# A change to a kernel

A Trainium2 kernel in raw Bass. Each change is traced through the code before it is run; then its result is given, and at the end why.

## The inputs

From the reference program:

~~~python
D_MODEL = 2048
BATCH = 1
SEQ = 512
DEPTH = 2
N_MIXERS = 4
MIX_WIDTH = D_MODEL
GROUP_WIDTH = MIX_WIDTH // N_MIXERS
HEAD_DIM = 128
N_HEADS = GROUP_WIDTH // HEAD_DIM
GLA_DK = HEAD_DIM // 2
GLA_DV = HEAD_DIM
GLA_RANK = 16
GLA_GATE_NORM = 16.0
GLA_CHUNK = 64
SWA_KV_HEADS = N_HEADS // 2
SWA_WINDOW = 128
DIFF_DQK = HEAD_DIM // 2
DIFF_BLOCK = 128
GDN_CONV = 4
GDN_CHUNK = 64
NORM_EPS = 1e-6
PROJ_SIZES = (
    N_HEADS * GLA_DK, N_HEADS * GLA_DK, N_HEADS * GLA_DV, GLA_RANK, GROUP_WIDTH,
    N_HEADS * HEAD_DIM, SWA_KV_HEADS * HEAD_DIM, SWA_KV_HEADS * HEAD_DIM, GROUP_WIDTH,
    N_HEADS * 2 * DIFF_DQK, N_HEADS * 2 * DIFF_DQK, N_HEADS * HEAD_DIM, GROUP_WIDTH,
    3 * GROUP_WIDTH, N_HEADS, N_HEADS, GROUP_WIDTH,
)
PROJ_WIDTH = 7192
kernel_name = "hybrid_parallel_heads_gla_swa_diff_gdn"
_drawn_inputs = setup_inputs
def setup_inputs(seed: int = 0) -> dict:
    key = jax.random.key(seed)
    ks = jax.random.split(key, 20)
    f32 = jnp.float32
    nrm = lambda k, shape: jax.random.normal(k, shape, f32)
    dt = jnp.exp(jax.random.uniform(ks[17], (DEPTH, N_HEADS), f32) * (math.log(0.1) - math.log(0.001)) + math.log(0.001))
    return {
        'x': nrm(ks[0], (BATCH, SEQ, D_MODEL)),
        'norm_g': 1.0 + 0.02 * nrm(ks[1], (DEPTH, D_MODEL)),
        'w_in': nrm(ks[2], (DEPTH, D_MODEL, PROJ_WIDTH)) * D_MODEL ** -0.5,
        'w_out': nrm(ks[3], (DEPTH, MIX_WIDTH, D_MODEL)) * MIX_WIDTH ** -0.5,
        'gla_w_lr2': nrm(ks[4], (DEPTH, GLA_RANK, N_HEADS * GLA_DK)) * GLA_RANK ** -0.5,
        'gla_b_lr2': 0.1 * nrm(ks[5], (DEPTH, N_HEADS * GLA_DK)),
        'gla_norm_g': 1.0 + 0.02 * nrm(ks[6], (DEPTH, GLA_DV)),
        'swa_q_norm_g': 1.0 + 0.02 * nrm(ks[7], (DEPTH, HEAD_DIM)),
        'swa_k_norm_g': 1.0 + 0.02 * nrm(ks[8], (DEPTH, HEAD_DIM)),
        'swa_sinks': nrm(ks[9], (DEPTH, N_HEADS)),
        'diff_q_norm_g': 1.0 + 0.02 * nrm(ks[10], (DEPTH, DIFF_DQK)),
        'diff_k_norm_g': 1.0 + 0.02 * nrm(ks[11], (DEPTH, DIFF_DQK)),
        'diff_lambda': 0.1 * nrm(ks[12], (DEPTH, 4, DIFF_DQK)),
        'diff_subln_g': 1.0 + 0.02 * nrm(ks[13], (DEPTH, HEAD_DIM)),
        'gdn_conv_w': nrm(ks[14], (DEPTH, GDN_CONV, 3 * GROUP_WIDTH)) * GDN_CONV ** -0.5,
        'gdn_A_log': jnp.log(jax.random.uniform(ks[15], (DEPTH, N_HEADS), f32, 1.0, 16.0)),
        'gdn_dt_bias': dt + jnp.log(-jnp.expm1(-dt)),
        'gdn_norm_g': 1.0 + 0.02 * nrm(ks[16], (DEPTH, HEAD_DIM)),
    }
def setup_inputs(seed=0):
    import zlib
    import numpy as np
    out = dict(_drawn_inputs(seed))
    spreads = {}
    factors = {'gla_b_lr2': 3.2,
     'gla_norm_g': 6.782,
     'swa_q_norm_g': 8.0,
     'swa_k_norm_g': 8.0,
     'diff_q_norm_g': 8.0,
     'diff_k_norm_g': 8.0,
     'diff_lambda': 4.35,
     'diff_subln_g': 8.0,
     'gdn_norm_g': 7.168,
     'swa_sinks': 64.0}
    for name, (base, spread) in spreads.items():
        noise = np.random.default_rng([zlib.crc32(name.encode()), seed]).standard_normal(out[name].shape)
        drawn = base * np.exp(spread * noise) if base else spread * noise
        out[name] = __import__('jax').numpy.asarray(drawn.astype(out[name].dtype))
    for name, factor in factors.items():
        out[name] = (out[name] * factor).astype(out[name].dtype)
    return out
~~~

## The kernel

This version passes the check below. Parts that the changes do not touch are left out, as marked.

~~~python
import math
from contextlib import ExitStack
import concourse.bass as bass
import numpy as np
from concourse import mybir
F32 = mybir.dt.float32
F32R = mybir.dt.float32r
U8 = mybir.dt.uint8
ALU = mybir.AluOpType
ACT = mybir.ActivationFunctionType
AX = mybir.AxisListType
P = 128
DEPTH, SEQ, D_MODEL = 2, 512, 2048
TILES = SEQ // P
KT = D_MODEL // P
GW = 512
HEADS, HD, DK = 4, 128, 64
CH = 64
# ... lines 19 to 25 left out
CHUNKS = ["dq", "dk", "dv", "dz", "bz", "az", "aq", "av", "bq", "bkv", "cq", "ck", "cv", "cz"]
GATES = ("dz", "az", "bz", "cz")
OUT_GROUPS = [3, 0, 1, 2]
IN_KTS = len(CHUNKS) * KT
OUT_KTS = TILES * 3 * HEADS
LAST_KTS = TILES * HEADS
LAYER_KTS = IN_KTS + OUT_KTS + LAST_KTS
PAIRS = LAYER_KTS // 2
RAW, HI, RING = 3, 3, 4
FIRST_HI = KT // 2
NSM = RANK + 2 * HEADS
SM = 32
SMALL_ROWS = P - 8
SLOT = dict(dq=4, dk=5, dv=8, dz=3, bz=4, az=5, aq=6, av=7, bq=11, bkv=9, cq=3, ck=11, cv=12, cz=5)
Y_TURNED = dict(dz=10, az=13)
QT_SLOT = 8
FIRST_SLOT, SLOTS = 3, 11
# ... lines 43 to 50 stand in the diff
NPR = 14 + 4 * DK
BLK = 32
SEEN = P + BLK
GAP = 9
class Steps:
    def __init__(self, sem, steps, before=0):
        self.sem, self.steps, self.before = sem, steps, before
        self.place = {s: i + 1 for i, s in enumerate(steps)}
# ... lines 59 to 73 left out
T = range(TILES)
# ... lines 75 to 98 left out
def gdn_dve():
    y = "y0 y1 y2 y3".split()
    out = ["0.kn", "1.kn"] + [f"{t}.dx{h}" for t in (0, 1) for h in H]
    for u in TWOS:
# ... lines 103 to 108 left out
        out += [f"u{u}.{x}{i}" for i in SUBST for x in ("row", "part", "sum")]
# ... lines 110 to 199 left out
def hybrid_trunk(nc, x, wstream, wsmall, pcol, prow, wlr, cf, masks, out, rows, hops):
    ctx = ExitStack()
    with ctx:
        def sb(name, shape, dt=F32):
            return ctx.enter_context(nc.sbuf_tensor(name, shape, dt))
        def sem(name):
            return ctx.enter_context(nc.semaphore(name))
        slots = sb("slots", [P, SLOTS, TILES, GW])
        actT_hi = sb("actT_hi", [P, KT, SEQ], F32R)
        actT_lo = sb("actT_lo", [P, KT, SEQ], F32R)
        w_raw = sb("w_raw", [P, RAW, 2, GW])
        w_hi = sb("w_hi", [P, HI, 2, GW], F32R)
        w_lo = sb("w_lo", [P, RING, GW], F32R)
        ws = sb("ws", [P, KT * SM])
        halves = sb("halves", [P, 2 * GW + P], F32R)
        zeros = sb("zeros", [P, 1])
        general = sb("general", [P, 2, GW])
        cf_sb = sb("cf_sb", [P, cf.shape[1]])
        mask_sb = sb("mask_sb", [P, masks.shape[1] + P], U8)
        pcol_all = sb("pcol_all", [P, DEPTH, NPC])
        prow_all = sb("prow_all", [P, DEPTH, 12])
        neg_lam = sb("neg_lam", [P, DEPTH])
# ... lines 222 to 234 left out
        xT = slots[:, XSLOT - FIRST_SLOT:XSLOT - FIRST_SLOT + 4].rearrange("p a b c -> p (a b) c")
        sq = slots[:, 11 - FIRST_SLOT:13 - FIRST_SLOT].rearrange("p a b c -> p (a b) c")
        sumsq = slot(10)[:, 0]
        sumsq_hi, sumsq_lo, ones_r = halves[:, 0:GW], halves[:, GW:2 * GW], halves[:, 2 * GW:]
# ... lines 239 to 253 left out
        def heads(ap):
            return ap.unsqueeze(1).broadcast_to([P, HEADS, 128])
        def cols(ap, n=128, parts=P):
            return ap.unsqueeze(2).broadcast_to([parts, ap.shape[1], n])
        acc = [ctx.enter_context(nc.psum_tensor(f"acc{i}", [P, GW], F32)) for i in range(4)]
# ... lines 259 to 264 stand in the diff
        U["QN"] = U["EI"] + (gen[1], unit(9, 1))
        U["SQ"] = slot(13)[:, 2:4].rearrange("p a (h c) -> p (a h) c", h=HEADS)
        two_tt = slot(13)[:, 0:2].rearrange("p a (h c) -> p (a h) c", h=HEADS)
        X2 = slot(13)[:, 2].rearrange("p (n r c) -> p n r c", n=4, r=2)
        X2_by_r = slot(13)[:, 2].rearrange("p (n r c) -> p r n c", n=4, r=2)
# ... lines 270 to 272 left out
        row_blk, part_blk = (mix[2 + i][:, 0:8 * BLK].rearrange("p (n c) -> p n c", n=8) for i in range(2))
# ... lines 274 to 277 left out
        end_y7 = mix[1][:, 0:256].rearrange("p (h c) -> p h c", h=HEADS)
        end_pt = mix[1][:, 256:512].rearrange("p (h c) -> p h c", h=HEADS)
# ... lines 280 to 286 left out
        V = dict(G=s12[:, 128:640].rearrange("p (m c) -> p m c", m=2), EB=s12[:, 640:896],
                 ENB=s13[:, 512:768], EBT=s12[:, 0:128].rearrange("p (j q c) -> p j q c", j=2, q=2),
                 QD=s13[:, 0:256], KI=s13[:, 256:512],
                 GH=halves[:, 0:GW].rearrange("p (m c) -> p m c", m=2),
                 GL=halves[:, GW:2 * GW].rearrange("p (m c) -> p m c", m=2), UPTO=halves[:, 2 * GW:],
                 QKT=(s12[:, 1536:2048], s12[:, 1024:1536]), GATE=unit(13, 3), SQO=gen[1], AT=gen[0],
# ... lines 293 to 296 left out
        W = dict(QT=slot(QT_SLOT), KT=s6[:, 0:1024].rearrange("p (g n) -> p g n", g=2), GATE=unit(6, 3),
# ... lines 298 to 303 left out
        Z = dict(S=((f10[0], f10[1]), (f10[2], f10[3])), WT=(unit(4, 0), unit(4, 1)), OS=unit(4, 2), SQO=unit(4, 3),
                 WTS=slot(4)[:, 0:2].rearrange("p a (n c) -> p (a n) c", c=P),
                 LONG_WTS=slot(9).rearrange("p a (n c) -> p (a n) c", c=P), LONG_S=(slot(10), slot(8)),
                 YT=s13[:, GW:4 * GW].rearrange("p (h n) -> p h n", h=HEADS),
# ... lines 308 to 310 left out
        sa, sb2, sc, sd, se = (stat[:, 32 + 4 * i:36 + 4 * i] for i in range(5))
        cden = stat[:, 52:60]
        lam_exp = stat[:, 88:88 + 2 * DEPTH]
        rsb_q, rsb_k = stat[:, 64:80], stat[:, 80:88]
        lam_sums = stat[:, 52:52 + 2 * DEPTH]
# ... lines 316 to 322 stand in the diff
        dve_passed, pe_passed = sem("dve_passed"), sem("pe_passed")
        hi_in = [sem(f"hi_in{i}") for i in range(HI)]
        hi_made, half_made = sem("hi_made"), sem("half_made")
        w_ready = sem("w_ready")
        ws_ready = sem("ws_ready")
# ... lines 328 to 330 left out
        kt_done = sem("kt_done")
        acc_ready, acc_free = sem("acc_ready"), sem("acc_free")
        xres_in, xout = [sem(f"xres_in{n}") for n in T], sem("xout")
# ... lines 334 to 336 left out
        N_ACC = len(CHUNKS) + 2 * TILES
        def kt_value(l, kt):
            return l * LAYER_KTS + (RING + kt + 1)
        def acc_free_value(l, q, b):
            return l * (4 * N_ACC) + (4 * q + b + 1)
        def acc_free_after(l, q, b):
            return l * (4 * N_ACC) + (4 * q + b + 5)
        def wait_acc(eng, l, q, b, last_kt):
            if b < 3:
                eng.wait_ge(acc_ready, l * (3 * N_ACC) + (3 * q + b + 1))
            else:
                eng.wait_ge(kt_done, kt_value(l, last_kt))
        def lay(prefix, *parts):
            return [f"{prefix}{p}" for p in parts]
        X_ACT = Steps(sem("x_act"), names("hi", range(4)) + names("sq", range(4)) +
                      [f"{s}{k}" for k in range(4, KT) for s in ("hi", "sq")])
        X_DVE = Steps(sem("x_dve"), [f"lo{k}" for k in range(6)] + ["pair0", "lo6", "g0"] + [f"lo{k}" for k in range(7, 10)] +
                      ["pair1", "four1", "g1", "lo10", "lo11"] + ["pair2"] + [f"lo{k}" for k in range(12, 16)] +
# ... lines 355 to 363 left out
        S_DVE = Steps(sem("setup_dve"), ["smT", "xr", "turned", "ba", "b1", "beta", "nbeta", "av", "sp",
# ... lines 365 to 390 left out
        def _(sp):
            def x_in(n):
                k = X_PIECES[n]
                k = slice(k.start, k.stop)
                sp.dma_start(xT[:, k], x.rearrange("(k p) n -> p k n", p=P)[:, k]).then_inc(xin[n], 16)
            def weights(i):
                if i >= RAW:
                    sp.wait_ge(w_ready, 2 * (i - RAW) + 2)
# ... lines 399 to 412 stand in the diff
                        weights(l * PAIRS + i)
                    if l == 0 and i in (RAW, RAW + 2):
                        x_in(EARLY_X + (i - RAW) // 2)
                    if i == RAW + 2:
                        sp.wait_ge(ws_ready, l + 1)
                        if l:
# ... lines 419 to 424 stand in the diff
            pool.memset(zeros[:, :], 0.0).then_inc(zeros_done, 1)
            def masks():
                pool.wait_ge(masks_in, 16)
                pool.wait_ge(consts_in, 16)
                pool.tensor_copy(mask_sb[:, 0:masks_n], slot(3).rearrange("p a b -> p (a b)")[:, 0:masks_n]) \
                    .then_inc(masks_done, 1)
                pool.tensor_copy(m_upto, upto).then_inc(masks_done, 1)
            def small_weights(l):
# ... lines 433 to 435 left out
                pool.tensor_tensor(each, each, pcol_all[:, l, 0:KT].unsqueeze(2).broadcast_to([P, KT, SM]), ALU.mult) \
                    .then_inc(ws_ready, 1)
            def high_halves(g):
                if g >= HI:
                    pool.wait_ge(kt_done, RING + 2 * (g - HI) + 2)
                pool.dma_start(w_hi[:, g % HI].rearrange("p a n -> p (a n)"),
                               wstream[g:g + 1].rearrange("a p n -> p (a n)")).then_inc(hi_in[g % HI], 16)
            for l in range(DEPTH):
                for i in range(PAIRS):
# ... lines 445 to 449 left out
                    follows = FIRST_HI <= g + 1 < DEPTH * PAIRS
                    dense_only = i < KT // 2 or i >= PAIRS - LAST_KTS // 2
# ... lines 452 to 454 left out
                    if g >= FIRST_HI:
                        pool.wait_ge(hi_in[g % HI], len(range(FIRST_HI + (g - FIRST_HI) % HI, g + 1, HI)) * 16)
                    for k in range(2):
                        n = 2 * g + k
                        if n < 2:
                            continue
                        if n == 2:
                            pool.wait_ge(w_ready, 2)
                        if g < FIRST_HI:
                            pool.wait_ge(hi_made, n + 1)
                        pool.wait_ge(kt_done, n + 1)
                        pool.tensor_tensor(w_lo[:, n % RING], w_raw[:, g % RAW, k], w_hi[:, g % HI, k].bitcast(F32),
                                           ALU.subtract).then_inc(w_ready, 1)
# ... lines 468 to 470 left out
        def _(pe):
            pe.sem_inc(kt_done, RING)
            pe.wait_ge(ones_done, 1)
            for _ in range(4):
                nc.tensor.matmul(mix[3][:, 0:256], smT[:, 0:P], smT[:, 0:256], start=True, stop=True)
# ... lines 476 to 482 stand in the diff
                pe.wait_ge(X_ACT.sem, X_ACT.at(0, f"hi{n}"))
                if n == 0:
                    pe.wait_ge(half_made, 1)
                for b in range(4):
                    if b == (2 if n == 0 else 0):
                        pe.wait_ge(hi_made, n + 1)
                    nc.tensor.matmul(acc[b][:, :], hi[:, cs[b]], actT_hi[:, n], start=(n == 0), stop=False)
                pe.wait_ge(X_DVE.sem, X_DVE.at(0, f"lo{n}"))
                for b in range(4):
                    nc.tensor.matmul(acc[b][:, :], hi[:, cs[b]], actT_lo[:, n], start=False, stop=False)
                pe.wait_ge(w_ready, n + 1)
                for b in range(4):
# ... lines 495 to 505 stand in the diff
                        ahead(k)
                    hi, lo = w_hi[:, n // 2 % HI, n % 2], w_lo[:, n % RING]
                    pe.wait_ge(w_ready, l * LAYER_KTS + (kt0 + k + 1))
                    for b in range(4):
                        if k == 0:
                            pe.wait_ge(acc_free, acc_free_value(l, q, b))
                        c = slice(b * P, b * P + P)
                        a = act_kt + k
                        if turned:
                            terms = [(hi[:, c], actT_hi[:, a]), (hi[:, c], actT_lo[:, a]), (lo[:, c], actT_hi[:, a])]
# ... lines 516 to 523 stand in the diff
                            last.then_inc(acc_ready, 1)
                        if mixer and b % 2 and k >= skip:
                            n = 2 * (k - skip) + b // 2 + 1
# ... lines 527 to 532 stand in the diff
                        pass
            def gdn(l):
                q, k, v = (slot(CONV[c]) for c in ("dq", "dk", "dv"))
                def quarters():
                    for x in range(2):
                        for g in range(2):
                            for j in range(2):
                                for r in range(2):
                                    n = 2 * x + g
                                    yield (x, n, 2 * g + r, slice(CH * j, CH * j + CH), j, slice(CH * r, CH * r + CH), r,
                                           slice(CH * n, CH * n + CH))
# ... lines 544 to 549 left out
                def products(t, bank, lhsT, rhs, step):
                    for h in H:
                        last = nc.tensor.matmul(mh[bank][:, h], lhsT[:, h], rhs[:, h], start=True, stop=True)
# ... lines 553 to 791 left out
                        last = nc.tensor.transpose(mh[2][:, h], Z["S"][h // 2][0][:, 256 * (h % 2):256 * (h % 2) + P],
                                                   ident)
# ... lines 794 to 834 left out
            def x_sums(l):
# ... lines 836 to 838 left out
                nc.tensor.matmul(mix[1][:, :], ones_r, sumsq_hi, start=True, stop=False)
                nc.tensor.matmul(mix[1][:, :], ones_r, sumsq_lo, start=False, stop=True) \
# ... lines 841 to 846 left out
            for l in range(DEPTH):
                def h_ready(k, l=l):
                    if l or k:
                        pe.wait_ge(X_DVE.sem, X_DVE.at(l, f"lo{k}"))
                project(l, 0, 0, KT, 0, turned=True, ahead=h_ready)
# ... lines 852 to 855 left out
                for k in range(0, KT, 4):
                    for i in range(4):
                        rows = slice(SM * i, SM * i + SM)
                        last = nc.tensor.matmul(mix[0][rows, :], ws[:, (k + i) * SM:(k + i) * SM + SM], xT[:, k + i],
                                                start=(k == 0), stop=(k + 4 == KT))
                last.then_inc(S_PE.sem, S_PE.one("small"))
                project(l, 1, KT, KT, 0, turned=True)
                def decay_ready(k, l=l):
                    if k == 8:
                        pe.wait_ge(S_DVE.sem, S_DVE.at(l, "gA"))
                        gl = glog[:, :, :].rearrange("p t h -> p (t h)")
                        last = nc.tensor.matmul(mix[2][0:TILES * HEADS, 0:P], gl, upto_all, start=True, stop=True)
                        last.then_inc(S_PE.sem, S_PE.one("dec"))
                project(l, 2, 2 * KT, KT, 0, turned=True, ahead=decay_ready)
                delta = gdn(l)
                project(l, 3, 3 * KT, KT, 0, mixer=delta, stages=GDN_STAGES["dz"], skip=8,
                        last_of=False)
                for t in T:
                    project(l, 4 + t, (4 + t) * KT, KT, 0, mixer=delta, stages=GDN_STAGES[CHUNKS[4 + t]],
                            last_of=t == TILES - 1)
                for t in T:
                    project(l, 8 + t, (8 + t) * KT, KT, 0, mixer=gla(l, t), stages=7, skip=1, spread=0.87)
                for i in range(2):
# ... lines 879 to 881 left out
                    project(l, 12 + i, (12 + i) * KT, KT, 0, mixer=both(), stages=(13, 13)[i], skip=(2, 0)[i],
                            spread=(0.95, 0.85)[i])
                for n in T:
# ... lines 885 to 888 left out
                            pe.wait_ge(S_DVE.sem, S_DVE.at(l, f"ylo{k}"))
                    project(l, 14 + n, IN_KTS + 12 * n, 12, 0, turned=True, ahead=y_ready, mixer=dif(l, TILES - 1 - n),
                            stages=(LONG_STAGES[3], LONG_STAGES[2], 9, 8)[n], skip=(2 if n == 0 else 0),
                            spread=(1.0, 0.8, 0.85, 0.6)[n])
                for n in T:
# ... lines 894 to 900 stand in the diff
            act.sem_inc(xout, 1)
            def take_out(l, c, banks=range(4)):
                q = CHUNKS.index(c)
                for b in banks:
                    wait_acc(act, l, q, b, q * KT + KT - 1)
                    r = xr_half[:, b:b + 1] if c in GATES else xr[:, b, 0:1]
                    nc.scalar.activation(slot(SLOT[c])[:, b], acc[b][:, :], ACT.Copy, scale=r) \
                        .then_inc(acc_free, 1)
# ... lines 909 to 913 left out
            def x_high(l, k):
                if l:
                    n, b = k // 4, k % 4
                    act.wait_ge(acc_free, acc_free_after(l - 1, 18 + n, b))
                    if k >= 12:
                        act.wait_ge(kt_done, kt_value(l - 1, LAYER_KTS - 1))
                elif k in [p.start for p in X_PIECES]:
                    act.wait_ge(xin[[p.start for p in X_PIECES].index(k)], 16)
                nc.scalar.activation(actT_hi[:, k], xT[:, k], ACT.Copy, scale=pcv(l, PC["norm"] + k)) \
                    .then_inc(X_ACT.sem, X_ACT.one(f"hi{k}"))
            def x_square(l, k):
                if k >= 8 and k % 4 == 0:
                    act.wait_ge(X_DVE.sem, X_DVE.at(l, f"g{k//4-2}"))
                nc.scalar.activation(sq[:, k % 8], xT[:, k], ACT.Square).then_inc(X_ACT.sem, X_ACT.one(f"sq{k}"))
            def x_split(l, k):
                x_high(l, k)
                for m in {0: (), 1: (), 2: (), 3: range(4)}.get(k, (k,)):
                    x_square(l, m)
            def x_scale(l):
                s = lambda step: (S_ACT.sem, S_ACT.one(step))
                act.wait_ge(S_PE.sem, S_PE.at(l, "rsum"))
                nc.scalar.activation(rrow, mix[1][:, :], ACT.Ln, bias=eps_t[:, :], scale=1.0 / D_MODEL) \
                    .then_inc(*s("lnr"))
# ... lines 937 to 942 stand in the diff
            def w_hi_first(g):
                if g:
                    act.wait_ge(raw_in[g % RAW], g // RAW * 16 + 16)
                if g >= HI:
                    act.wait_ge(kt_done, RING + 2 * (g - HI) + 2)
                for k in range(2):
# ... lines 949 to 964 stand in the diff
                        act.dma_start(prow_all[:, l], prow[l, 0:12].partition_broadcast(P)).then_inc(params_in, 16)
                        act.dma_start(slot(3)[:, 2 + l, 0:NPR], prow[l].partition_broadcast(P)).then_inc(params_in, 16)
                if k == 12:
                    act.dma_start(cf_sb[:, :], cf).then_inc(consts_in, 16)
                if k == KT - 1:
                    act.dma_start(slot(3).rearrange("p a b -> p (a b)")[:, 0:masks_n], masks).then_inc(masks_in, 16)
            for l in range(DEPTH):
                act.dma_start(wlr_sb[:, :], wlr[l:l + 1].rearrange("a r n -> (a r) n")).then_inc(wlr_in, 16)
                x_scale(l)
                def conv_gate(c):
# ... lines 975 to 977 left out
                    for b in range(4):
                        act.wait_ge(acc_free, acc_free_after(l, q, b))
                        nc.scalar.activation(slot(CONV[c])[:, b], slot(SLOT[c])[:, b], ACT.Copy,
# ... lines 981 to 989 left out
                if l == 0:
                    act.wait_ge(lam_steps, 2 * DEPTH)
                    nc.scalar.activation(lam_exp, lam_sums, ACT.Exp).then_inc(lam_act, 1)
                act.wait_ge(S_DVE.sem, S_DVE.at(l, "ba"))
                nc.scalar.activation(xr_half[:, :], xr[:, :, 0], ACT.Copy, scale=0.5) \
# ... lines 995 to 1011 left out
                nc.scalar.activation(turned_logs, mix[2][0:TILES * HEADS, 0:P], ACT.Copy) \
# ... lines 1013 to 1017 left out
                nc.scalar.activation(glog[:, :, :].rearrange("p t h -> p (t h)"), logs[:, 0], ACT.Copy) \
# ... lines 1019 to 1031 left out
                def gdn():
# ... lines 1033 to 1049 left out
                    for u in TWOS:
# ... lines 1051 to 1055 left out
                        for t in (a, b):
                            x = t % 2
                            w(D_DVE, f"{t}.nt3")
                            for i in range(P // BLK):
                                r = slice(BLK * i, BLK * i + BLK)
# ... lines 1061 to 1066 left out
                        for i in range(GAP):
                            yield
                            if u == 0 and i < TILES:
                                if i == 0:
                                    act.wait_ge(acc_free, acc_free_after(l, CHUNKS.index("dz"), 3))
# ... lines 1072 to 1082 left out
                        nc.scalar.activation(Y2, y_out, ACT.Copy).then_inc(*s(f"u{u}.y"))
                        for i in range(P // BLK):
                            r = slice(BLK * i, BLK * i + BLK)
                            nc.scalar.activation(two_tt[r, :, r], Y_blk[r], ACT.Copy).then_inc(*s(f"u{u}.td{i}"))
# ... lines 1087 to 1096 left out
                        for x in range(2):
                            nc.scalar.activation(two_tt[0:CH, 4 * x:4 * x + 4, CH:P], end_pt[CH * x:CH * x + CH],
                                                 ACT.Copy).then_inc(*s(f"u{u}.pt{x}"))
# ... lines 1100 to 1144 left out
                for t in T:
# ... lines 1146 to 1185 left out
                    if CHUNKS[8 + t] == "bq":
                        act.wait_ge(acc_free, acc_free_after(l, CHUNKS.index("bq"), 3))
# ... lines 1188 to 1190 left out
                    if CHUNKS[8 + t] == "cq":
                        act.wait_ge(acc_free, acc_free_after(l, CHUNKS.index("cq"), 3))
# ... lines 1193 to 1198 left out
                    if CHUNKS[8 + t] == "bkv":
                        act.wait_ge(acc_free, acc_free_after(l, CHUNKS.index("bkv"), 3))
# ... lines 1201 to 1204 left out
                def y_hi(k):
                    act.wait_ge(kt_done, kt_value(l, IN_KTS - KT + k))
# ... lines 1207 to 1243 left out
                act.wait_ge(acc_free, acc_free_after(l, CHUNKS.index("ck"), 3))
# ... lines 1245 to 1247 left out
                for t in T:
# ... lines 1249 to 1261 left out
                    for i, p in enumerate(TURNED):
# ... lines 1263 to 1271 left out
                    if t == 0:
                        w(B_PE, "pt0")
                        nc.scalar.activation(W["PT"][:, 0:2, 0:P],
                                             mix[0][:, :].rearrange("p (h c) -> p h c", h=2)[:, :, 0:P], ACT.Copy) \
# ... lines 1276 to 1287 left out
                if l:
                    act.wait_ge(xout, l * (16 * TILES) + 1)
                def residual(n):
                    k = slice(4 * n, 4 * n + 4)
                    act.dma_start(xT[:, k], (out if l else x).rearrange("(k p) n -> p k n", p=P)[:, k]) \
# ... lines 1293 to 1305 left out
                for t in back:
# ... lines 1307 to 1331 left out
                    if t == 0:
                        w(C_PE, "t")
                        nc.scalar.activation(Z["WTS"][:, 0:HEADS], mh[2], ACT.Copy).then_inc(*s("wT"))
                        act.wait_ge(CZ_DVE.sem, CZ_DVE.at(l, "t1"))
                        nc.scalar.activation(actT_hi[:, 3 * HEADS:KT, P:SEQ], Z["YT"], ACT.Copy,
# ... lines 1337 to 1345 left out
                act.wait_ge(S_PE.sem, S_PE.at(l, "yT"))
                nc.scalar.activation(actT_hi[:, 3 * HEADS:KT, 0:P], mh[0], ACT.Copy, scale=pcv(l, PC["y"] + 3 * HEADS)) \
                    .then_inc(S_ACT.sem, S_ACT.one("yhiB"))
                o = out.rearrange("(k p) n -> p k n", p=P)
                for n in T:
# ... lines 1351 to 1364 stand in the diff
                dve.sem_inc(dve_passed, 1)
            dve.memset(eps_t[:, :], EPS)
            dve.memset(smT[:, :], 1.0).then_inc(ones_done, 1)
            def lambda_sums():
                dve.wait_ge(params_in, 16 * 2 * DEPTH)
                for l in range(DEPTH):
# ... lines 1371 to 1376 left out
            def lambdas():
# ... lines 1378 to 1380 left out
                dve.wait_ge(lam_steps, 2 * DEPTH + 1)
                dve.tensor_tensor(neg_lam[:, :], neg_lam[:, :], slot(3)[:, 2:2 + DEPTH, PR["linit"]], ALU.subtract) \
# ... lines 1383 to 1388 left out
                dve.tensor_tensor(yc, yc, slot(3)[:, 2:2 + DEPTH, PR["one_less"]:PR["one_less"] + 1]
                                  .broadcast_to([P, DEPTH, 4]), ALU.mult).then_inc(lam_steps, 1)
                dve.wait_ge(lam_steps, 2 * DEPTH + 5)
            def x_lo(l, k):
                dve.wait_ge(X_ACT.sem, X_ACT.at(l, f"hi{k}"))
                dve.scalar_tensor_tensor(actT_lo[:, k], xT[:, k], pcv(l, PC["norm"] + k),
                                         actT_hi[:, k].bitcast(F32), ALU.mult, ALU.subtract) \
# ... lines 1396 to 1404 stand in the diff
                a = 4 * (n % 2)
                dve.wait_ge(X_ACT.sem, X_ACT.at(l, f"sq{4*n+3}"))
                dve.tensor_tensor(sq[:, a:a + 2], sq[:, a:a + 2], sq[:, a + 2:a + 4], ALU.add) \
                    .then_inc(X_DVE.sem, X_DVE.one(f"pair{n}"))
            def x_total(l, n):
# ... lines 1410 to 1412 left out
                if n:
                    dve.tensor_tensor(sq[:, a], sq[:, a], sq[:, a + 1], ALU.add).then_inc(*s("four"))
                    dve.wait_ge(X_DVE.sem, X_DVE.at(l, f"four{n}"))
                    dve.tensor_tensor(sumsq, sumsq, sq[:, a], ALU.add).then_inc(*s("g"))
                else:
                    dve.tensor_tensor(sumsq, sq[:, a], sq[:, a + 1], ALU.add).then_inc(*s("g"))
            def gate(St, l, t, Zs, tmp):
# ... lines 1420 to 1422 left out
                dve.scalar_tensor_tensor(Zs, tmp, 1.0, Zs, ALU.add, ALU.mult).then_inc(St.sem, St.one(f"{t}.g3"))
# ... lines 1424 to 1441 left out
            for l in range(DEPTH):
# ... lines 1443 to 1458 left out
                def turned_out(c):
                    q = CHUNKS.index(c)
                    for b in range(4):
                        wait_acc(dve, l, q, b, q * KT + KT - 1)
                        dve.tensor_tensor(slot(SLOT[c])[:, b], acc[b][:, :], rrow, ALU.mult).then_inc(acc_free, 1)
# ... lines 1464 to 1467 left out
                dve.tensor_tensor(smT[0:SMALL_ROWS, :], mix[0][0:SMALL_ROWS, :], rrow[0:SMALL_ROWS, :], ALU.mult).then_inc(*si("smT"))
                by_block = lambda ap: ap.rearrange("p (t r c) -> p t r c", t=TILES, c=BLK)
                for r in range(P // BLK):
                    rs_ = slice(BLK * r, BLK * r + BLK)
# ... lines 1472 to 1478 left out
                last.then_inc(*si("turned"))
                sw("turned")
                dve.reduce_sum(small[:, :, :], rows_of[:, :, :, RANK:RANK + 2 * HEADS].rearrange("p g t c -> p t c g"),
                               AX.X).then_inc(*si("ba"))
                def taps(c, b):
# ... lines 1484 to 1486 left out
                    dve.wait_ge(acc_free, acc_free_after(l, q, b))
                    dve.wait_ge(CONV_ACT.sem, CONV_ACT.at(l, f"{c}{b}t3"))
                    for i, prev in ((2, None), (1, "t2"), (0, "t1")):
# ... lines 1490 to 1492 left out
                        dve.scalar_tensor_tensor(dst[:, d:], src[:, 0:SEQ - d], tap[i], dst[:, d:],
                                                 ALU.mult, ALU.add).then_inc(CONV_DVE.sem, CONV_DVE.one(f"{c}{b}t{i}"))
# ... lines 1495 to 1524 left out
                dve.tensor_scalar(beta[:, :, :], beta[:, :, :], 1.0, None, ALU.add).then_inc(*si("b1"))
# ... lines 1526 to 1530 left out
                dve.tensor_tensor(av, av, prow_all[:, l, PR["dtb"]:PR["dtb"] + 4].unsqueeze(1)
                                  .broadcast_to([P, TILES, HEADS]), ALU.add).then_inc(*si("av"))
# ... lines 1533 to 1538 left out
                dve.scalar_tensor_tensor(glog[:, :, :], av, 0.0, t16, ALU.max, ALU.add).then_inc(*si("sp"))
# ... lines 1540 to 1548 left out
                if l:
                    dve.wait_ge(xout, l * (16 * TILES) + 1)
# ... lines 1551 to 1557 left out
                dve.tensor_scalar(after_row, logs_row, whole, -1.0, ALU.subtract, ALU.mult).then_inc(*si("after"))
# ... lines 1559 to 1634 left out
                def new_state(t):
                    gw(D_PE, f"{t}.s")
                    if t:
                        for h in H:
                            dve.scalar_tensor_tensor(U["S"][:, h], U["S"][:, h], decs[:, 2, t, h:h + 1], mh[1][:, h],
                                                     ALU.mult, ALU.add).then_inc(*gi(f"{t}.{('s0', 's1', 's2', 's')[h]}"))
                    else:
                        dve.tensor_copy(U["S"], mh[1]).then_inc(*gi(f"{t}.s"))
                def outputs(t):
                    gw(D_PE, f"{t}.o")
                    if t:
                        gw(D_DVE, f"{t}.qs")
                        dve.tensor_tensor(U["QS"][t % 2], mh[0], U["QS"][t % 2], ALU.add).then_inc(*gi(f"{t}.o"))
                    else:
                        dve.tensor_copy(U["QS"][0], mh[0]).then_inc(*gi(f"{t}.o"))
                def block_inverse(u):
# ... lines 1651 to 1657 left out
                    for i in SUBST:
# ... lines 1659 to 1663 left out
                        dve.tensor_tensor(part_blk[:, :, 0:n], row_blk[:, :, 0:n],
                                          N_blk[:, :, i:i + 1].broadcast_to([P, 8, n]), ALU.mult) \
                            .then_inc(*gi(f"u{u}.part{i}"))
# ... lines 1667 to 1737 left out
                dve.memset(V["S"][:, 0], 0.0).then_inc(A_DVE.sem, A_DVE.one("zero_s"))
# ... lines 1739 to 1817 left out
                for t in T:
# ... lines 1819 to 1822 left out
                    if t == 0:
                        dve.wait_ge(acc_free, acc_free_after(l, CHUNKS.index("av"), 3))
# ... lines 1825 to 1828 left out
                    turned = V["QKT"][t % 2].rearrange("p (n c) -> p n c", n=4)
                    for r in QUADS:
                        for c in QUADS:
                            rows, cs = slice(BLK * r, BLK * r + BLK), slice(BLK * c, BLK * c + BLK)
                            dve.transpose(turned[cs, :, rows], both[rows, :, cs]).then_inc(*s(f"qk{r}{c}"))
                    grown = V["EB"].rearrange("p (q c) -> p q c", q=2)
                    for j in range(2):
                        for c in QUADS:
                            rows, cs = slice(CH * j + BLK, CH * j + CH), slice(BLK * c, BLK * c + BLK)
                            dve.transpose(V["EBT"][cs, j], grown[rows, :, cs]).then_inc(*s(f"d{j}{c}"))
# ... lines 1839 to 1847 left out
                    for j in range(2 if t < TILES - 1 else 1):
# ... lines 1849 to 1851 left out
                        dve.tensor_tensor(new, mh[j][:, 0:2], old, ALU.add).then_inc(*s(f"u{j}"))
# ... lines 1853 to 1881 left out
                def y_lo(k):
# ... lines 1883 to 1885 left out
                    dve.scalar_tensor_tensor(actT_lo[:, k], src, pcv(l, PC["y"] + k),
                                             actT_hi[:, k].bitcast(F32), ALU.mult, ALU.subtract) \
# ... lines 1888 to 1897 left out
                def turn_c(t, pieces):
                    for p in pieces:
# ... lines 1900 to 1910 left out
                for t in T:
# ... lines 1912 to 1917 left out
                    for h in H:
                        w(B_PE, f"s{h//2}")
                        dve.scalar_tensor_tensor(W["SB"][:, h, 0:n], win[:, 256 - n:256], -SLOPES_B[h],
                                                 mix[2 + h // 2][:, 256 * (h % 2):256 * (h % 2) + n],
                                                 ALU.mult, ALU.add).then_inc(*s(f"b{h}"))
# ... lines 1923 to 1933 left out
                    dve.tensor_tensor(sd, sb2, prow_all[:, l, PR["sink"]:PR["sink"] + 4], ALU.add).then_inc(*s("es"))
# ... lines 1935 to 1942 left out
                    dve.tensor_tensor(se, sc, sd, ALU.add).then_inc(*s("den"))
# ... lines 1944 to 1946 left out
                    if t:
                        turned = banks[:, 0:2].rearrange("p b (h c) -> p (b h) c", h=2)[:, :, 0:P]
                        dve.tensor_tensor(W["PT"][:, :, 0:P], turned, heads(after_all), ALU.mult).then_inc(*s("PTp"))
                        dve.tensor_tensor(W["PT"][:, :, P:2 * P], turned, heads(upto_all), ALU.mult).then_inc(*s("PTo"))
                    else:
                        dve.tensor_copy(W["PT"][:, 2:4, 0:P],
                                        mix[1][:, :].rearrange("p (h c) -> p h c", h=2)[:, :, 0:P]).then_inc(*s("PT1"))
# ... lines 1954 to 1965 left out
                def turn_cz(t):
                    dve.wait_ge(C_DVE.sem, C_DVE.at(l, f"{t}.y3"))
                    src = slot(SLOT["cz"])[:, t].rearrange("p (h c) -> p h c", h=HEADS)
                    for r in range(P // BLK):
                        for f in range(P // BLK):
                            rs_, fs = slice(BLK * r, BLK * r + BLK), slice(BLK * f, BLK * f + BLK)
# ... lines 1972 to 1974 left out
                def y_lo_c(part, src, toks):
                    dve.wait_ge(S_ACT.sem, S_ACT.at(l, f"yhi{part}"))
                    hi, lo = (a[:, 3 * HEADS:KT, toks] for a in (actT_hi, actT_lo))
                    dve.scalar_tensor_tensor(lo, src, pcv(l, PC["y"] + 3 * HEADS), hi.bitcast(F32), ALU.mult,
# ... lines 1979 to 1984 stand in the diff
                turn_bz(TILES - 1, range(P // BLK))
                for k in range(HEADS, 3 * HEADS):
                    y_lo(k)
                dve.wait_ge(hop_out, 32 * TILES * (l + 1))
# ... lines 1989 to 1999 left out
                for t in back:
# ... lines 2001 to 2003 left out
                    def pair_max(g):
                        w(C_PE, f"s{g}")
                        for i in range(2):
                            h = 2 * g + i
                            for m in range(2):
                                dve.scalar_tensor_tensor(Z["S"][g][m][:, 256 * i:256 * i + n],
                                                         dist[:, 384 - P * t:384 - P * t + n], -SLOPES_C[h],
                                                         mix[2 * g + m][:, 256 * i:256 * i + n], ALU.mult, ALU.add) \
# ... lines 2012 to 2016 left out
                    def pair_weights(g):
# ... lines 2018 to 2024 left out
                        for i in range(2):
                            h, c = 2 * g + i, slice(256 * i, 256 * i + n)
                            dve.scalar_tensor_tensor(Z["S"][g][0][:, c], Z["S"][g][1][:, c], stat[:, 24 + h:25 + h],
                                                     Z["S"][g][0][:, c], ALU.mult, ALU.add).then_inc(*s(f"w{h}"))
                    def turn_weights():
# ... lines 2030 to 2036 left out
                        for r in range(P // BLK):
                            for f in range(P // BLK):
                                rs_, fs = slice(BLK * r, BLK * r + BLK), slice(BLK * f, BLK * f + BLK)
# ... lines 2040 to 2054 left out
                    def long_weights(h):
# ... lines 2056 to 2064 left out
                        dve.scalar_tensor_tensor(S[0], S[1], stat[:, 24 + h:25 + h], S[0],
                                                 ALU.mult, ALU.add).then_inc(*s(f"w{h}"))
                    for h in H if t >= TWO_HEADS else ():
                        S = [a[:, h] for a in Z["LONG_S"]]
                        w(C_PE, f"s{h}")
                        for m in range(2):
                            dve.scalar_tensor_tensor(S[m][:, 0:n], dist[:, 384 - P * t:384 - P * t + n], -SLOPES_C[h],
                                                     mix[2 * (h % 2) + m][:, 0:n], ALU.mult, ALU.add) \
# ... lines 2073 to 2125 left out
def kernel(**inputs):
# ... lines 2127 to 2129 left out
    L = DEPTH
# ... lines 2131 to 2136 left out
    wstream = np.ascontiguousarray(ws).reshape(L * PAIRS, P, 2 * GW)
# ... lines 2138 to 2178 left out
~~~

## The check

Each version is built for the chip and then run in the instruction-level simulator with its race detector on. The run must end, and the outputs must be finite and agree with the reference within bounds. A version can fail by a data race, a semaphore race, a deadlock, NaN or inf, wrong values, a read of memory that it has not written, or a refusal by the build. The simulator fills memory that was never written with NaN and refuses most reads of bytes that still belong to an earlier tile.

## Change 1, to the kernel above

~~~diff
--- before.py
+++ after.py
@@ -43,8 +43,8 @@
 GDN_STAGES = dict(dz=4, bz=10, az=10, aq=9, av=9)
 CONV = dict(dq=10, dk=11, dv=12)
 XSLOT = 6
-X_PIECES = [range(0, 1), range(1, 2), range(2, 4), range(4, 6), range(6, 8), range(8, 12), range(12, 16)]
-EARLY_X = 5
+X_PIECES = [range(0, 1), range(1, 2), range(2, 3), range(3, 4), range(4, 6), range(6, 8), range(8, 12), range(12, 16)]
+EARLY_X = 6
 PC = dict(norm=0, y=16, gq_b=32, gk_b=33, gq_c=34, gk_c=35, conv=36)
 NPC = 36 + 12 * 4
 PR = dict(sink=0, alog=4, dtb=8, lam=12, linit=12 + 4 * DK, one_less=13 + 4 * DK)
@@ -259,6 +259,7 @@
         banks = ctx.enter_context(nc.psum_tensor("mix", [P, 4, GW], F32))
         mix = [banks[:, i] for i in range(4)]
         mh = [m.rearrange("p (h c) -> p h c", h=HEADS) for m in mix]
+        last_half = mix[0][:, 0:256]
         U = dict(S=unit(8, 0), W=unit(8, 1), R=(unit(8, 3), unit(7, 3)), QS=(unit(8, 2), gen[1]),
                  KE=(unit(9, 0), unit(9, 1)), QK=(unit(9, 2), unit(9, 3)), NT=(unit(7, 0), unit(7, 1)),
                  EX=(unit(6, 0), unit(6, 1)), EI=(unit(6, 2), unit(6, 3)), TT=(unit(13, 0), unit(13, 1)))
@@ -316,7 +317,7 @@
         norm_in = sem("norm_in")
         consts_in, params_in = sem("consts_in"), sem("params_in")
         xin = [sem(f"xin{n}") for n in range(len(X_PIECES))]
-        first_raw_in = sem("first_raw_in")
+        first_raw_in, half_raw_in = sem("first_raw_in"), sem("half_raw_in")
         raw_in = [sem(f"raw_in{i}") for i in range(RAW)]
         zeros_done, ones_done, masks_done = sem("zeros_done"), sem("ones_done"), sem("masks_done")
         wlr_in, masks_in = sem("wlr_in"), sem("masks_in")
@@ -399,14 +400,17 @@
                 sp.dma_start(w_raw[:, i % RAW].rearrange("p a n -> p (a n)"),
                              wstream[i:i + 1].rearrange("a p n -> p (a n)")).then_inc(raw_in[i % RAW], 16)
             x_in(0)
-            sp.dma_start(w_raw[:, 0, 0], wstream[0][:, 0:GW]).then_inc(first_raw_in, 16)
+            sp.dma_start(w_raw[:, 0, 0, 0:256], wstream[0][:, 0:256]).then_inc(half_raw_in, 16)
             sp.dma_start(w_raw[:, 0, 1], wstream[0][:, GW:2 * GW]).then_inc(raw_in[0], 16)
             x_in(1)
+            sp.wait_ge(xin[0], 16)
+            x_in(2)
             weights(1)
-            x_in(2)
+            x_in(3)
+            sp.wait_ge(xin[1], 16)
             weights(2)
-            x_in(3)
             x_in(4)
+            x_in(5)
             for l in range(DEPTH):
                 for i in range(PAIRS):
                     if l * PAIRS + i >= RAW:
@@ -419,6 +423,9 @@
                             sp.wait_ge(S_PE.sem, S_PE.at(l - 1, "small"))
                             sp.wait_ge(Q_ACT.sem, Q_ACT.at(l - 1, f"q{TILES-1}"))
                         sp.dma_start(ws[:, :], wsmall[l:l + 1].rearrange("a p n -> p (a n)")).then_inc(ws_in, 16)
+            sp.wait_ge(acc_free, acc_free_after(DEPTH - 1, N_ACC - 1, 3) + 1)
+            sp.dma_start(out.rearrange("(k p) n -> p k n", p=P)[:, KT - 1, 256:GW], xT[:, KT - 1, 256:GW]) \
+                .then_inc(xout, 16)
         @block.gpsimd
         def _(pool):
             pool.sem_inc(ws_ready, 1)
@@ -476,7 +483,7 @@
             def plain():
                 pe.sem_inc(pe_passed, 1)
             def first_tiles(n):
-                hi, lo = w_hi[:, 0, n], w_lo[:, n]
+                hi, lo = w_hi[:, n // 2, n % 2], w_lo[:, n]
                 cs = [slice(b * P, b * P + P) for b in range(4)]
                 if n == 0:
                     pe.wait_ge(acc_free, acc_free_value(0, 0, 3))
@@ -495,11 +502,15 @@
                     last = nc.tensor.matmul(acc[b][:, :], lo[:, cs[b]], actT_hi[:, n], start=False, stop=False)
                 last.then_inc(kt_done, 1)
             def project(l, q, kt0, kts, act_kt, turned=False, ahead=None, mixer=None, stages=1, skip=0,
-                        spread=1.0, last_of=True):
+                        spread=1.0, last_of=True, by_bank=False):
+                def pieces(b):
+                    if by_bank and b == 3:
+                        return (acc[3][:, 0:256], slice(0, 256)), (last_half, slice(256, GW))
+                    return ((acc[b][:, :], slice(0, GW)),)
                 slots_n, given = int(spread * 2 * (kts - skip)), 0
-                for k in range(kts):
+                for k in range(kts - 2 if by_bank else kts):
                     n = l * LAYER_KTS + kt0 + k
-                    if n < 2:
+                    if n < 4:
                         first_tiles(n)
                         continue
                     if ahead:
@@ -516,8 +527,9 @@
                         else:
                             terms = [(actT_hi[:, a, c], hi), (actT_hi[:, a, c], lo), (actT_lo[:, a, c], hi)]
                         for i, (lhsT, rhs) in enumerate(terms):
-                            last = nc.tensor.matmul(acc[b][:, :], lhsT, rhs, start=(k == 0 and i == 0),
-                                                    stop=(k == kts - 1 and i == 2))
+                            for bank, cs in pieces(b):
+                                last = nc.tensor.matmul(bank, lhsT, rhs[:, cs], start=(k == 0 and i == 0),
+                                                        stop=(k == kts - 1 and i == 2))
                         if b == 3:
                             last.then_inc(kt_done, 1)
                         elif k == kts - 1:
@@ -527,6 +539,20 @@
                             while given * slots_n < n * stages and given < stages:
                                 next(mixer, None)
                                 given += 1
+                if by_bank:
+                    n = l * LAYER_KTS + kt0 + kts - 2
+                    pe.wait_ge(w_ready, n + 2)
+                    for b in range(4):
+                        c = slice(b * P, b * P + P)
+                        for bank, cs in pieces(b):
+                            for k in range(2):
+                                hi, lo, a = w_hi[:, n // 2 % HI, k], w_lo[:, (n + k) % RING], act_kt + kts - 2 + k
+                                for i, (w, y) in enumerate(((hi, actT_hi), (hi, actT_lo), (lo, actT_hi))):
+                                    last = nc.tensor.matmul(bank, w[:, c], y[:, a, cs], start=False,
+                                                            stop=(k == 1 and i == 2))
+                            if b < 3 or cs.start == 0:
+                                last.then_inc(acc_ready, 1)
+                    last.then_inc(kt_done, 2)
                 assert not mixer or given == stages
                 if mixer and last_of:
                     for _ in mixer:
@@ -894,7 +920,8 @@
                     def c_ready(k, n=n, l=l):
                         if n == 0 and k == 0:
                             pe.wait_ge(S_DVE.sem, S_DVE.at(l, "yloB"))
-                    project(l, 18 + n, IN_KTS + OUT_KTS + 4 * n, 4, 12, turned=True, ahead=c_ready)
+                    project(l, 18 + n, IN_KTS + OUT_KTS + 4 * n, 4, 12, turned=True, ahead=c_ready,
+                            by_bank=(l == DEPTH - 1 and n == TILES - 1))
         @block.scalar
         def _(act):
             act.sem_inc(acc_free, 4)
@@ -937,6 +964,7 @@
                 act.wait_ge(S_ACT.sem, S_ACT.at(l, "lnr"))
                 nc.scalar.activation(rrow, rrow, ACT.Exp, scale=-0.5).then_inc(*s("rrow"))
             act.dma_start(pcol_all[:, :, :], pcol.rearrange("l p n -> p l n")).then_inc(norm_in, 16)
+            act.dma_start(w_raw[:, 0, 0, 256:GW], wstream[0][:, 256:GW]).then_inc(first_raw_in, 16)
             act.wait_ge(zeros_done, 1)
             nc.scalar.activation(stat[:, 95:96], zeros[:, :], ACT.Copy)
             act.wait_ge(norm_in, 16)
@@ -949,16 +977,15 @@
                     if g == 0:
                         act.wait_ge((first_raw_in, raw_in[0])[k], 16)
                     if g == k == 0:
-                        nc.scalar.activation(w_hi[:, 0, 0, 0:256], w_raw[:, 0, 0, 0:256], ACT.Copy).then_inc(half_made, 1)
                         nc.scalar.activation(w_hi[:, 0, 0, 256:], w_raw[:, 0, 0, 256:], ACT.Copy).then_inc(hi_made, 1)
                         continue
                     nc.scalar.activation(w_hi[:, g % HI, k], w_raw[:, g % RAW, k], ACT.Copy).then_inc(hi_made, 1)
             for k in range(KT):
-                if k == 0:
-                    x_split(0, 0)
+                if k in (0, 2):
+                    x_split(0, k)
                 if k % 2 == 0:
                     w_hi_first(k // 2)
-                if k:
+                if k not in (0, 2):
                     x_split(0, k)
                 if k == 9:
                     for l in range(DEPTH):
@@ -1351,14 +1378,15 @@
                     if l == DEPTH - 1 and n == TILES - 1:
                         for b in range(4):
                             act.wait_ge(acc_free, acc_free_after(l, 18 + n, b))
-                            act.dma_start(o[:, 4 * n + b], xT[:, 4 * n + b]).then_inc(xout, 16)
+                            cs = slice(0, 256 if b == 3 else GW)
+                            act.dma_start(o[:, 4 * n + b, cs], xT[:, 4 * n + b, cs]).then_inc(xout, 16)
                     else:
                         act.wait_ge(acc_free, acc_free_after(l, 18 + n, 3))
                         act.dma_start(o[:, 4 * n:4 * n + 4], xT[:, 4 * n:4 * n + 4]).then_inc(xout, 16)
                     if l + 1 < DEPTH:
                         for k in range(4 * n, 4 * n + 4):
                             x_split(l + 1, k)
-            act.wait_ge(xout, 16 * (TILES * DEPTH + 3) + 1)
+            act.wait_ge(xout, 16 * (TILES * DEPTH + 4) + 1)
         @block.vector
         def _(dve):
             def plain():
@@ -1396,9 +1424,14 @@
                     .then_inc(X_DVE.sem, X_DVE.one(f"lo{k}"))
             def x_low_halves(l, ks):
                 for k in ks:
+                    if l == k == 0:
+                        dve.wait_ge(half_raw_in, 16)
+                        dve.tensor_copy(w_hi[:, 0, 0, 0:256], w_raw[:, 0, 0, 0:256]).then_inc(half_made, 1)
                     x_lo(l, k)
                     if l == 0 and k < 2:
                         dve.wait_ge(hi_made, k + 1)
+                        if k == 0:
+                            dve.wait_ge(half_made, 1)
                         dve.tensor_tensor(w_lo[:, k], w_raw[:, 0, k], w_hi[:, 0, k].bitcast(F32), ALU.subtract) \
                             .then_inc(w_ready, 1)
             def x_pairs(l, n):
@@ -1979,6 +2012,14 @@
                                              ALU.subtract).then_inc(*si(f"ylo{part}"))
                 def add(q, n, last_kt):
                     for b in range(4):
+                        if l == DEPTH - 1 and q == N_ACC - 1 and b == 3:
+                            dve.wait_ge(acc_ready, DEPTH * 3 * N_ACC + 1)
+                            xs = xT[:, 4 * n + b, 0:256]
+                            dve.tensor_tensor(xs, acc[b][:, 0:256], xs, ALU.add).then_inc(acc_free, 1)
+                            wait_acc(dve, l, q, b, last_kt)
+                            xs = xT[:, 4 * n + b, 256:GW]
+                            dve.tensor_tensor(xs, last_half, xs, ALU.add).then_inc(acc_free, 1)
+                            continue
                         wait_acc(dve, l, q, b, last_kt)
                         xs = xT[:, 4 * n + b]
                         dve.tensor_tensor(xs, acc[b][:, :], xs, ALU.add).then_inc(acc_free, 1)
~~~

### Trace

1. Inventory, in diff order.
- `X_PIECES` gains a piece (8 in all), `EARLY_X` 5 to 6; this touches `xin`.
- `last_half = mix[0][:, 0:256]` is a new name in PSUM bank mix0.
- New semaphore `half_raw_in`.
- SP: the first weight load is cut to columns 0:256. Waits on `xin[0]` and `xin[1]` are added and the loads reordered. At the end there is a wait on `acc_free` and a half-block store to `out`.
- PE: `first_tiles` indexes `w_hi[:, n // 2, n % 2]` and covers n < 4. `project` gains `by_bank`, used only for l=1, n=3.
- ACT: new DMA of w_raw columns 256:512, its copy of the lower half removed, `x_split(0, 2)` moved ahead, last store halved, final `xout` total changed.
- DVE: copies the lower half of w_hi, waits `half_made`, and splits the last addition.

2. Do the x pieces still match? The starts are 0,1,2,3,4,6,8,12, with indices 0 to 7. SP issues 0 to 5 up front, then `x_in(EARLY_X + (i - RAW) // 2)` for i=3 and i=5 gives 6 and 7. Each has its own semaphore, and `x_high` waits on it at 16. All eight arrive once.

3. Can the new SP waits block? `sp.wait_ge(xin[0], 16)` follows `x_in(0)`, and `xin[1]` follows `x_in(1)`. Both depend on DMAs already issued. ACT at k=2 now does `x_split(0, 2)`, needing x piece 2, issued before weights(1), then `w_hi_first(1)` needing `raw_in[1]`. Neither returns to SP. weights(3) waits `w_ready` 2, after DVE's two low halves. No cycle.

4. First weight tile: who writes each byte before it is read? w_raw[:,0,0,0:256] comes from SP with `half_raw_in`; DVE waits 16 and copies to w_hi with `half_made` 1. Columns 256:512 come on the ACT queue with `first_raw_in`; ACT waits 16, copies, `hi_made` 1. Column ranges on both sides are [P,256]. PE waits `half_made` 1, then at b=2 `hi_made` 1, so banks 0 and 1 read columns 0:256 and banks 2 and 3 the rest.

5. DVE's w_lo[:,0] reads all 512 columns of both tensors. The upper half is ordered through `hi_made` 1, the lower through its own `half_made` 1. The Trainium skill's VectorE page warns that same-engine read-after-write is not safe without a semaphore; `dve.wait_ge(half_made, 1)` is that wait. The operands are SBUF, which VectorE may read and write. The F32 to F32R copy has the types of the former ACT copy, and the low half subtracts whatever high half was stored. The skill does not say how VectorE rounds to F32R.

6. Is slot 0 reused too soon? SP's `weights(3)` overwrites w_raw[:,0] after `w_ready` 2, which follows the copies and both subtractions. ACT overwrites w_hi[:,0] for g=3 after `kt_done` 4+0+2=6, so tiles 0 and 1 are finished by PE, which had waited on DVE's copy. Ordered.

7. `first_tiles` for n=2 and 3: w_hi indices (1,0) and (1,1), w_lo 2 and 3, equal to n//2%3 and n%4. For n=2, PE waits `hi` step 2, `hi_made` 3, `lo2`, `w_ready` 3. ACT's g=1 makes `hi_made` 3 and 4; gpsimd waits `hi_made` 3 and `kt_done` 3 (initially 4) and raises `w_ready` to 3. ACT's step order remains hi0, hi1, hi2, hi3, then the squares, since k=3 still issues all four, so the `Steps` numbers hold. The skipped `ahead(k)` wait on lo{k} is present inside. `kt_done` gains one each. `start` is true only at n=0.

8. Ordinary `project` now uses `pieces(b)` with one entry, slice 0:512. rhs is [P,512] in both the turned and unturned forms, so behaviour is the same.

9. `by_bank` values: LAYER_KTS = 224+48+16 = 288, N_ACC = 22. For l=1, n=3, kt0=284, kts=4. The loop runs k=0,1 (tiles 572, 573), `kt_done` plus one each. At the tail n = 288+284+2 = 574, even, so tiles 574 and 575 share one w_hi slot; lo slots are 574%4=2 and 575%4=3. PE waits `w_ready` 576, equal to the ordinary value for k=3. Activations are 12+2+k = 14 and 15. Right operands.

10. Could gpsimd need a `kt_done` that PE gives only later? Low half 575 waits 576 = 4+572, meaning tiles through 571. The high DMA of pair 287 waits 4+568+2 = 574. Both are met before the tail, so the final jump of 2 starves nobody.

11. PSUM flags: at k=0, i=0, bank 3's two pieces each start, one in acc3 and one in mix0. The PSUM page says `first_mm` clears a whole 2 KiB bank per quadrant; had both halves shared a bank, the second start would spoil the first group's accumulation. They are in separate banks, with one open group in each. Tail matmuls use start=False and stop at k=1, i=2. Sums are complete.

12. Is mix0 free at that moment? Its earlier uses include transposes at `yT`, ACT's `yhiB` read of `mh[0]`, and the low-half read. PE waits `yloB` at n=0, before the n=3 projection; `y_lo_c` waits `yhiB` first. Older ACT and DVE reads precede these on their FIFO queues. The last projections carry no mixer, and there is no following layer. The arguments of the `yloB` call are left out, but its increment comes at its completion.

13. `acc_ready`: 66 per layer. Before q=21 in layer 1 it is 66+63 = 129; tail banks 0, 1, 2 make 130 to 132, and the first piece of bank 3 makes 133. DVE waits `DEPTH * 3 * N_ACC + 1` = 133. The second piece gives `kt_done` 4+576 = 580 = kt_value(1, 287). While PE writes mix0, DVE reads acc3: different banks, no collision.

14. `acc_free`: initial 4 plus 176 gives 180 at the first half, 181 at the second. ACT waits acc_free_after(1,21,3) = 88+84+3+5 = 180 and stores columns 0:256. SP waits 181 and stores 256:512. DVE meanwhile writes only the disjoint half.

15. `xout`: 1 + 16 times (4 + 3 + 4 + 1) = 193; the final wait is 16*(8+4)+1 = 193. The mid wait of 65 for layer 1 cannot be met by SP's store, which depends on additions after the residual load. That load also read the same rows of `out`, and completed before DVE added.

16. Weighing: no fault was traced. The riskiest access is the matmul into `last_half`, whose bank had mixer data; `pe.wait_ge(S_DVE.sem, S_DVE.at(l, "yloB"))` closes it. The next is DVE's new half copy, closed by `half_made`. What remains is the omitted lines around the mix0 readers and VectorE's F32R conversion. The forecast is a pass.

Verdict before the run: it passes the check (chance of passing: 88 in 100).

### Result

The version passed the check. It also gave the right result on a Trainium2 chip.

## Why change 1 passed

A near version failed with a data race:

~~~text
PsumBankConflict: PSUM bank conflict (core 0): DVE READ(acc3) and the earlier PE WRITE(acc3) both use PSUM bank 3, partitions 0-31, and nothing orders them: the earlier instruction is PE instruction #7941 and engine DVE is only synchronized with PE instructions through #7938.
Prior Instruction I-11918 :  PE Matmult out=[dt.float32@acc3_set+256:[[512, 128], [1, 256]]] in=[dt.float32r@actT_hi_set+7936:[[8192, 128], [1, 256]], dt.float32r@w_lo_set+1920:[[2048, 128], [1, 128]]] start_tensor_calc=False stop_tensor_calc=True tile_size=(128, 128) tile_position=(0, 0)  update:S[kt_done]++1
[cut]
~~~

From that version to this one:

~~~diff
--- before.py
+++ after.py
@@ -260,4 +260,5 @@
         mix = [banks[:, i] for i in range(4)]
         mh = [m.rearrange("p (h c) -> p h c", h=HEADS) for m in mix]
+        last_half = mix[0][:, 0:256]
         U = dict(S=unit(8, 0), W=unit(8, 1), R=(unit(8, 3), unit(7, 3)), QS=(unit(8, 2), gen[1]),
                  KE=(unit(9, 0), unit(9, 1)), QK=(unit(9, 2), unit(9, 3)), NT=(unit(7, 0), unit(7, 1)),
@@ -503,4 +504,8 @@
             def project(l, q, kt0, kts, act_kt, turned=False, ahead=None, mixer=None, stages=1, skip=0,
                         spread=1.0, last_of=True, by_bank=False):
+                def pieces(b):
+                    if by_bank and b == 3:
+                        return (acc[3][:, 0:256], slice(0, 256)), (last_half, slice(256, GW))
+                    return ((acc[b][:, :], slice(0, GW)),)
                 slots_n, given = int(spread * 2 * (kts - skip)), 0
                 for k in range(kts - 2 if by_bank else kts):
@@ -523,6 +528,7 @@
                             terms = [(actT_hi[:, a, c], hi), (actT_hi[:, a, c], lo), (actT_lo[:, a, c], hi)]
                         for i, (lhsT, rhs) in enumerate(terms):
-                            last = nc.tensor.matmul(acc[b][:, :], lhsT, rhs, start=(k == 0 and i == 0),
-                                                    stop=(k == kts - 1 and i == 2))
+                            for bank, cs in pieces(b):
+                                last = nc.tensor.matmul(bank, lhsT, rhs[:, cs], start=(k == 0 and i == 0),
+                                                        stop=(k == kts - 1 and i == 2))
                         if b == 3:
                             last.then_inc(kt_done, 1)
@@ -536,24 +542,16 @@
                 if by_bank:
                     n = l * LAYER_KTS + kt0 + kts - 2
-                    if ahead:
-                        ahead(kts - 2)
-                        ahead(kts - 1)
                     pe.wait_ge(w_ready, n + 2)
                     for b in range(4):
                         c = slice(b * P, b * P + P)
-                        for k in (kts - 2, kts - 1):
-                            hi, lo = w_hi[:, n // 2 % HI, k % 2], w_lo[:, (n + k - kts + 2) % RING]
-                            a = act_kt + k
-                            for part in range(2) if b == 3 and k == kts - 1 else (None,):
-                                cs = slice(0, GW) if part is None else slice(256 * part, 256 * part + 256)
+                        for bank, cs in pieces(b):
+                            for k in range(2):
+                                hi, lo, a = w_hi[:, n // 2 % HI, k], w_lo[:, (n + k) % RING], act_kt + kts - 2 + k
                                 for i, (w, y) in enumerate(((hi, actT_hi), (hi, actT_lo), (lo, actT_hi))):
-                                    last = nc.tensor.matmul(acc[b][:, cs], w[:, c], y[:, a, cs], start=False,
-                                                            stop=(k == kts - 1 and i == 2 and part != 0))
-                                if part == 0:
-                                    last.then_inc(acc_ready, 1)
-                            if b == 3:
-                                last.then_inc(kt_done, 1)
-                        if b < 3:
-                            last.then_inc(acc_ready, 1)
+                                    last = nc.tensor.matmul(bank, w[:, c], y[:, a, cs], start=False,
+                                                            stop=(k == 1 and i == 2))
+                            if b < 3 or cs.start == 0:
+                                last.then_inc(acc_ready, 1)
+                    last.then_inc(kt_done, 2)
                 assert not mixer or given == stages
                 if mixer and last_of:
@@ -2021,5 +2019,5 @@
                             wait_acc(dve, l, q, b, last_kt)
                             xs = xT[:, 4 * n + b, 256:GW]
-                            dve.tensor_tensor(xs, acc[b][:, 256:GW], xs, ALU.add).then_inc(acc_free, 1)
+                            dve.tensor_tensor(xs, last_half, xs, ALU.add).then_inc(acc_free, 1)
                             continue
                         wait_acc(dve, l, q, b, last_kt)
~~~

The easiest break is bank 3 of the last projection. DVE adds columns 0:256 after `acc_ready` reaches 133, while PE still computes columns 256:512.

The near version kept both halves in `acc[3]`. Its first-half increment preceded the second half's final three matmuls. DVE was synchronized through PE instruction #7938, and the message names #7941, a write at `acc3_set+256` that carries `kt_done`, against DVE's read of acc3. Disjoint columns did not help. The PSUM page states the rule: two engines must not access one bank × quadrant at once, whatever the columns, and the message reports a breach of it.

Here `return (acc[3][:, 0:256], slice(0, 256)), (last_half, slice(256, GW))` puts the second half in `mix[0]`, from its k == 0 start to its stop. The tail loops bank piece outermost, so the matmul that raises `acc_ready` to 133 is the last one issued into acc3, and matmuls complete in program order. DVE reads `last_half` only after `kt_done` reaches 580, raised by the last matmul. Each half has its own bank, so each `start` clears only its own bank's bits.

`mix[0]` is free of its printed earlier readers because PE waits for `yloB` before the layer's last four projections, and `y_lo_c` waits for `yhiB`, the last printed read of `mh[0]`.

The trace in hindsight. The forecast was right. Step 13 decided it: first piece at 133, then 580, with PE in mix0 and DVE in acc3. Step 11 closes the flags and step 12 the reuse of mix0. Step 12 rests partly on left-out lines (the `yloB` call and the older mix0 users), and so does step 15's claim that the residual load "completed before DVE added". Step 5 left VectorE's F32R conversion open. The passing check and the correct chip result settle these doubts for this version.

To carry over. When a consumer is released on part of a PSUM accumulator while TensorE still writes the rest, check that the two parts lie in different banks (or quadrants), not merely different columns, and that the borrowed bank's last readers are waited for.
